# A change to a kernel

A Trainium2 kernel in raw Bass. Each change is traced through the code before it is run; then its result is given, and at the end why.

## The inputs

From the reference program:

~~~python
D_MODEL = 1024
BATCH = 1
SEQ = 512
DEPTH = 2
CTX_LEN = 256
GRID_W = 64
EPS = 1e-6
A_WIDTH = D_MODEL // 4
A_HEADS = 4
A_HEAD_DIM = A_WIDTH // A_HEADS
CHUNK = 128
B_WIDTH = D_MODEL // 2
B_HEADS = 4
B_V_DIM = B_WIDTH // B_HEADS
B_QK_DIM = B_V_DIM // 2
ROPE_AXIS_DIM = B_QK_DIM // 2
ROPE_THETA = 10000.0
Q_BLOCK = 128
C_WIDTH = D_MODEL // 4
C_CONV = 31
MIX_WIDTH = A_WIDTH + B_WIDTH + C_WIDTH
QK_COLS = B_HEADS * 2 * B_QK_DIM
COL_A = 0
COL_Q = COL_A + 2 * A_WIDTH
COL_K = COL_Q + QK_COLS
COL_V = COL_K + QK_COLS
COL_C = COL_V + B_WIDTH
IN_COLS = COL_C + 2 * C_WIDTH
D_FF = ((8 * D_MODEL // 3 + 127) // 128) * 128
FFN_CONV = 3
F32 = jnp.float32
HEAD_DIM = 64
A_HEADS_2 = 8
A_KV_HEADS = 2
A_GROUP = A_HEADS_2 // A_KV_HEADS
B_HEADS_2 = 8
NA_ROWS = 8
NA_COLS = 16
MLA_HEADS = 16
MLA_Q_LORA = 768
MLA_KV_LORA = 256
MLA_NOPE_DIM = 64
MLA_ROPE_DIM = 32
MLA_V_DIM = 64
D_FF_2 = 2816
CONV_WIDTH = 3
N_MOD = 6
DEEPNORM_ALPHA = (2 * DEPTH) ** 0.25
def setup_inputs(seed=0):
    out = dict(first_inputs(seed))
    for name, value in second_inputs(seed + 1).items():
        if name != "x":
            out[name + "_2"] = value
    return out
def setup_inputs(seed=0):
    import zlib
    import numpy as np
    out = dict(_drawn_inputs(seed))
    spreads = {}
    factors = {'ln_v_g': 3.447,
     'ln_v_b': 7.989,
     'b_s': 7.976,
     'q_norm_g': 6.572,
     'k_norm_g': 6.123,
     'subln_g': 2.703,
     'conv_b': 8.0,
     'ln_c_g': 4.355,
     'ln_c_b': 8.0,
     'ffn_conv_b': 5.193,
     'ctx_2': 8.0,
     'c_ctx_2': 4.069,
     'l0_q_gain_2': 8.0,
     'l0_k_gain_2': 8.0,
     'l0_rpb_2': 6.536,
     'l0_ln1_b_2': 2.817,
     'l0_conv_b_2': 8.0,
     'l0_ln2_b_2': 2.819,
     'l1_cq_gain_2': 8.0,
     'l1_ckv_gain_2': 8.0,
     'l1_w_uq_2': 5.805,
     'l1_ln1_b_2': 2.945,
     'l1_conv_b_2': 36.073,
     'l1_ln2_b_2': 2.876}
    for name, (base, spread) in spreads.items():
        noise = np.random.default_rng([zlib.crc32(name.encode()), seed]).standard_normal(out[name].shape)
        drawn = base * np.exp(spread * noise) if base else spread * noise
        out[name] = __import__('jax').numpy.asarray(drawn.astype(out[name].dtype))
    for name, factor in factors.items():
        out[name] = (out[name] * factor).astype(out[name].dtype)
    return out
~~~

## The kernel

This version passes the check below. Parts that the changes do not touch are left out, as marked.

~~~python
import math
from contextlib import ExitStack, contextmanager
import numpy as np
import concourse.bass as bass
from concourse import mybir
ALU = mybir.AluOpType
ACT = mybir.ActivationFunctionType
AX = mybir.AxisListType
F32 = mybir.dt.float32
F32R = mybir.dt.float32r
P = 128
D = 1024
DC = D // P
# ... lines 14 to 19 left out
HFF = FFC // 2
KMAX = HFF
# ... lines 22 to 65 left out
        self.t0 = None
# ... lines 67 to 69 left out
def build(nc, d, out):
    lin = []
    def add(*a, **k):
        x = Linear(*a, **k)
        x.t0 = sum(y.n for y in lin)
# ... lines 75 to 125 left out
    with ctx:
        base = nc.sbuf_base
        arena = ctx.enter_context(nc.sbuf_tensor("arena", [P, (nc.sbuf_usable_end - base - 64) // 4], F32))
        at = [(base + 31) // 32 * 32]
        def place(name, shape, dt=F32, offset=None):
            nbytes = 4 * int(np.prod(shape[1:]))
            if offset is None:
                offset = at[0]
                at[0] += (nbytes + 31) // 32 * 32
            return nc.alloc_sbuf_tensor_at(name, shape, dt, offset=offset)
        def bank(name):
# ... lines 137 to 142 left out
        BIG = place("BIG", [P, 22 * TOK])
        big = lambda c: BIG[:, c * TOK:(c + 1) * TOK]
        MH = place("MH", [P, HFF, TOK], F32R, big0)
        ML = place("ML", [P, HFF, TOK], F32R, big0 + HFF * TOK * 4)
        CQH = place("CQH", [P, 6, LAT], F32R, big0)
# ... lines 148 to 154 stand in the diff
        pt0 = at[0]
        PT = place("PT", [P, NTC, LAT])
        vt0 = at[0]
        VT = place("VT", [P, NTC, 512])
        TMP = [place(f"TMP{i}", [P, TOK]) for i in range(3)]
        CST = place("CST", [P, CONST_COLS])
# ... lines 161 to 166 left out
        LAM = place("LAM", [P, 8])
# ... lines 168 to 170 left out
        IDENT, BONES = CST[:, 0:128], CST[:, 128:130]
# ... lines 172 to 209 left out
        EXR = [place(f"EXR{i}", [P, TOK], F32, r0 + 6 * LAT * 4 + (3 + i) * TOK * 4) for i in range(3)]
        VV = HHF[:, 0:3, LAT:TOK]
        QRP = [HLF[:, 2 * i:2 * i + 2, LAT:TOK] for i in range(2)]
        VTP = [X[:, 3 * i:3 * i + 3, LAT:TOK] for i in range(2)]
        assert 12 * LAT * 4 + 4 * TOK * 4 + 6 * LAT * 4 + 6 * TOK * 4 <= 22 * TOK * 4
# ... lines 215 to 222 stand in the diff
        class S:
            hi_ready = sem("hi_ready")
            lo_ready = sem("lo_ready")
            tile_done = sem("tile_done")
            tile_free = sem("tile_free")
# ... lines 228 to 236 left out
            dve_step = sem("dve_step")
# ... lines 238 to 267 left out
            turned = sem("turned")
# ... lines 269 to 280 left out
            mix_ready = sem("mix_ready")
            s_done = sem("s_done")
            max_ready = sem("max_ready")
            exp_done = sem("exp_done")
# ... lines 285 to 292 stand in the diff
            sig_done = sem("sig_done")
            conv_done = sem("conv_done")
            ffn_conv = sem("ffn_conv")
            ffn_silu = sem("ffn_silu")
# ... lines 297 to 323 left out
        class Walk:
# ... lines 325 to 328 left out
            def seen(self, sem, n=1, lag=0):
                self.taken[sem] = self.taken.get(sem, 0) + n
                return max(self.taken[sem] - lag, 0)
            def one(self, sem, at=None):
                if at is None:
                    self.made[sem] = self.made.get(sem, 0) + 1
                    at = self.made[sem]
                self.last = (sem, at)
                return 1
        PARAMS = {}
        for li, L in enumerate(layers):
# ... lines 340 to 388 left out
        def tiles(x, body):
# ... lines 390 to 395 left out
        def attention_groups(L):
            blk, l = L["blk"], L["l"]
            halves = [slice(0, 64), slice(64, 128)]
            groups = []
            seqs = [(0, LAT, 0, NTC)] + ([(LAT, CTX, LAT // P, CTX // P)] if l == 0 else [])
            def add_group(kind, seq, **k):
                q0, nq, j0, nj = seq
# ... lines 403 to 409 left out
            elif l == 0:
                slots = ["T0", "T1", 5, "H4", "H5", "H6"]
                for p in range(4):
                    for seq in seqs:
                        add_group("plain", seq, slots=slots, maps=[(big(p), big(4) if p // 2 == e else KSW, halves[e]) for e in range(2)],
                                  v=[lambda j, p=p: VTG[:, j, 64 * (p // 2):64 * (p // 2) + 64]] * 2, rows=halves, dst=p)
                for p in range(4):
                    for seq in seqs:
                        add_group("plain" if seq[0] else "near", seq, pair=p,
                                  slots=[0, 1] + ([5 + p, 9 + p] if p else ["H7", "L7"]) + ["T0", "T1", "T2", 5],
                                  maps=[(big(6 + p), big(10 + p), halves[e]) for e in range(2)],
                                  v=[lambda j, c=64 * (2 * p + e): VTB[:, j, c:c + 64] for e in range(2)], rows=halves, dst=4 + p)
            else:
                slots = ["T0", "T1", "T2", "E0", "E1", "E2"]
                for p in range(8):
# ... lines 425 to 436 stand in the diff
                    self.steps += [(G, [u]) for u in range(NTC - 2)] if G["nq"] == LAT else [(G, [0, 1])]
                self.n = len(self.steps) + self.lag + 1
# ... lines 439 to 448 stand in the diff
                    count["act"] += act
                    count["dve"] += dve
                    r.update(act_done=count["act"], dve_done=count["dve"])
                    read.append((count["act"], count["dve"]))
                    return r
                def turn_v(p):
                    return [new("v", True, False, pair=p, j0=j0, nj=nj) for j0, nj in ((0, 4), (4, 2))]
                self.first = turn_v(0) if self.mla else []
                self.rounds = []
                for n in range(self.n):
                    m, c = n - self.lag, n - self.lag - 1
                    rr = []
                    if 0 <= m < len(self.steps):
                        G, blocks = self.steps[m]
                        chunks = [(e, j, b) for e in range(len(G["v"])) for j in range(G["nj"]) for b in range(len(blocks))]
                        size = 3 if len(chunks) == 6 else 4
                        parts = [chunks[k:k + size] for k in range(0, len(chunks), size)]
                        for k, part in enumerate(parts):
                            on_dve = k == 0 or k == 2 and m % 2 == 0
                            rr.append(("p", not on_dve, on_dve, dict(step=m, chunks=part)))
                    if 0 <= c < len(self.steps) and self.closes(c):
                        rr.insert(2, ("o", True, not self.diff, dict(step=c)))
                    rr = [new(kind, a, d, **k) for kind, a, d, k in rr]
                    for r in rr:
                        if r["kind"] == "p":
                            for e in range(2):
                                if self.diff or any(f == e for f, _, _ in r["chunks"]):
# ... lines 476 to 483 stand in the diff
            def closes(self, n):
                return self.steps[n][1][-1] % 2 == 1
            def side(self, n, e):
                return 2 * (self.base["steps"] + n) + e
            def sides_end(self):
# ... lines 489 to 494 stand in the diff
            def slot_turned(self, n, e):
                m = n - len(self.steps[n][0]["slots"]) // 2
                return self.turned[m, e] if m >= 0 else 0
            def half_of(self, n):
                return self.base["halves"] + sum(self.closes(m) for m in range(n))
            def ring_cols(self, n):
                blocks = self.steps[n][1]
                at = 256 * (self.half_of(n) % 2) + P * (blocks[0] % 2)
                return slice(at, at + P * len(blocks))
            def out_cols(self, n):
                G, blocks = self.steps[n]
                at = G["q0"] + P * (blocks[-1] - 1)
                return slice(at, at + 256)
            def scores(self, n, e, b=0):
                G, blocks = self.steps[n]
                nk = G["nj"] * P
# ... lines 511 to 514 left out
            def probs(self, n, e, b=0):
                G, blocks = self.steps[n]
                nk = G["nj"] * P
                ex = self.slot(n, e)
                if self.mla:
                    return ex[:, 0:nk].rearrange("p (h k) -> p h k", h=2)
                return ex[:, b * nk:(b + 1) * nk]
# ... lines 522 to 524 left out
        def sum_col(n, e, b=0, k=1):
            at = 8 + 4 * (n % 2) + 2 * e + b
            return ATT[:, at:at + k]
        def inverse_col(n, e, b=0, k=1):
            at = 16 + 4 * (n % 4) + 2 * e + b
            return ATT[:, at:at + k]
# ... lines 531 to 538 stand in the diff
            out = []
            for e in range(2):
                k = [i for i, c in enumerate(r["chunks"]) if c[0] == e]
                if k:
                    out.append((e, sorted({r["chunks"][i][1] for i in k}), k[0]))
# ... lines 544 to 547 left out
        def _(sp):
            w = Walk(sp)
            def load(x, j, t):
                slot = t % 2
# ... lines 552 to 562 left out
                for c, m in pieces:
                    sp.dma_start(RAW[slot][:, 0:x.kc, at:at + m], rows[:, :, c:c + m]).then_inc(S.slab_landed[slot], 16)
# ... lines 565 to 577 left out
            for li, L in enumerate(layers):
# ... lines 579 to 586 left out
                sp.wait_ge(S.tile_done, L["w_out"].t0 + 1)
# ... lines 588 to 598 left out
        def _(pool):
# ... lines 600 to 625 left out
                                   QR[p // 2][64 * (p % 2):64 * (p % 2) + 64, :].rearrange("p (a n) -> p a n", a=2))\
                        .then_inc(S.qrp_landed[p % 2], 16)
            def attention(A):
                if A.mla:
                    for p in range(2):
# ... lines 631 to 644 stand in the diff
                        load_bias(G["pair"] + 1)
                    if A.mla and n % 4 == 1 and 1 <= n // 4 < 7:
                        p = n // 4 + 1
                        pool.wait_ge(S.hd_ready, p // 2 + 1)
                        pool.wait_ge(S.s_done, A.side(4 * (p - 1), 0))
# ... lines 650 to 660 left out
            for li, L in enumerate(layers):
                blk, l = L["blk"], L["l"]
                if li:
# ... lines 664 to 666 left out
                    if blk == 1 and l == 0:
                        up = layers[li - 1]["ffn"][1][0]
                        pool.wait_ge(S.tile_done, up.t0 + up.n)
# ... lines 670 to 672 left out
                    pool.wait_ge(S.tile_done, dn.t0 + dn.n)
# ... lines 674 to 709 left out
        def _(pe):
# ... lines 711 to 713 left out
            def mm(o, a, b, start, stop):
                return pe.matmul(o, a, b, start=start, stop=stop)
            def tile(t, kc, toks, hi, lo, out=None):
                slot = t % 2
# ... lines 718 to 778 left out
            def turn_tokens(j0, n, first):
                pe.wait_ge(S.x_landed[j0 > 0], 16 * first)
                rs_read()
                for j in range(j0, j0 + n):
                    if before := w.seen(S.in_copied, 1, 2):
                        pe.wait_ge(S.in_copied, before)
# ... lines 785 to 792 left out
            def norm(groups, toks, center, chunk, full=True, summed=False):
                rs_read()
                def statistics(n, grp):
                    e, cols, _ = norm_cols(n, toks, full)
                    if before := w.seen(S.std_ready, 1, 1):
                        pe.wait_ge(S.std_ready, before)
# ... lines 799 to 818 left out
                def broadcast(n):
                    e, _, rs = norm_cols(n, toks, full)
                    pe.wait_ge(S.rs_ready, w.seen(S.rs_ready))
                    if before := w.seen(S.rs_free, 1, 1):
                        pe.wait_ge(S.rs_free, before)
# ... lines 824 to 834 left out
            def turn_chunks(batches):
                rs_read()
                for b in batches:
                    if before := w.seen(S.turn_free, 1, 2):
                        pe.wait_ge(S.turn_free, before)
# ... lines 840 to 843 left out
                    last.then_inc(S.turned, w.one(S.turned))
# ... lines 845 to 847 left out
            def rope(chunks):
                pe.wait_ge(S.rope_landed, 48 * (li + 1))
                for c in chunks:
                    pe.wait_ge(S.rope_in, w.seen(S.rope_in))
                    if before := w.seen(S.rot_free, 1, 1):
                        pe.wait_ge(S.rot_free, before)
                    mm(AUX[:, 0:LAT], ROT[:], big(c)[:, 0:LAT], True, True).then_inc(S.rot_done, w.one(S.rot_done))
            def attention(A, L):
# ... lines 856 to 859 left out
                        pe.wait_ge(S.pt_dve, r["bank_dve"])
                def turn(r):
                    bank_free(r)
                    bank = turn_bank(r)
# ... lines 864 to 878 stand in the diff
                            j = r["j0"] + k
                            last = pe.transpose(bank[:, k * P:(k + 1) * P], VV[:, j // 2, P * (j % 2):P * (j % 2) + P], IDENT)
                    last.then_inc(S.t_done, 1)
                def scores(n, part):
                    G, blocks = A.steps[n]
                    ring = 2 if A.mla else 3
                    at = G["q0"] + blocks[0] * P
                    for e in range(2):
                        if part == 0 and A.side(n, e) >= ring:
                            pe.wait_ge(S.exp_done, A.side(n, e) - ring + 1)
                    if not A.mla:
                        for e in range(2):
                            qt, kt, rows = G["maps"][e]
                            ps = PS[(2 * n + e) % 3]
                            nk = G["nj"] * P
# ... lines 894 to 903 left out
                    if part == 0 and u == 0:
                        pe.wait_ge(S.qrp_landed[p % 2], 32 * (p // 2 + 1))
                        pe.wait_ge(S.tile_free, L["heads"][p][1].t0 + 1)
# ... lines 907 to 919 left out
                def values(r):
                    G, blocks = A.steps[r["step"]]
                    bank_free(r)
                    pe.wait_ge(S.pt_ready, A.copied[r["step"]][0])
                    pe.wait_ge(S.pt_dve, A.copied[r["step"]][1])
# ... lines 925 to 929 left out
                    last.then_inc(S.t_done, 1)
                def step(r):
                    (values if r["kind"] == "o" else turn)(r)
# ... lines 933 to 937 left out
                for n in range(A.n):
                    rr = A.rounds[n]
                    for r in rr[:2]:
                        step(r)
                    if n in A.tiles:
# ... lines 943 to 953 stand in the diff
            pe.wait_ge(S.const_landed, 16)
            pe.wait_ge(S.ones_ready, 1)
            def turn_rows(n):
                rows = ROW_TILES[n][0]
                pe.wait_ge(S.param_landed[n % 2], rows_landed(n))
                if n:
                    pe.wait_ge(S.par_copied, n)
                pe.transpose(AUX[:, 512:512 + rows], PSTG[n % 2][0:rows, :], IDENT[0:rows, 0:rows]).then_inc(S.par_turned, w.one(S.par_turned))
            turn_rows(0)
            for li, L in enumerate(layers):
# ... lines 964 to 973 left out
                if blk == 0:
                    pe.wait_ge(S.lam_in, w.seen(S.lam_in))
                    mm(AUX[:, 0:2], ONES[0:64, 0:1].to_broadcast([64, P]), LAM[0:64, 0:2], True, True).then_inc(S.lam_done, w.one(S.lam_done))
# ... lines 977 to 1004 left out
                if blk == 0:
                    pe.wait_ge(S.tile_free, L["w_in"].t0 + 20)
# ... lines 1007 to 1016 left out
                    for c in range(2):
                        if before := w.seen(S.gate_free, 1, 1):
                            pe.wait_ge(S.gate_free, before)
# ... lines 1020 to 1033 left out
                elif l == 0:
                    pe.wait_ge(S.tile_free, L["w_in"].t0 + 18)
# ... lines 1036 to 1043 left out
                else:
                    linear(L["w_in"], HH, HL, None, S.h_ready)
                    pe.wait_ge(S.tile_free, L["w_in"].t0 + 9)
                    norm([(0, 1)], TOK, False, lambda c: RCK[:, c, :])
                    norm([range(6)], LAT, False, lambda c: RCQ[:, c, :])
                    def rotate(src, n):
# ... lines 1050 to 1052 left out
                        mm(AUX[:, at:at + LAT], ROTM[:], src, True, True).then_inc(S.rot_done, w.one(S.rot_done))
# ... lines 1054 to 1058 left out
                    for c, x in enumerate(L["heads"][0]):
                        linear(x, *((CQH, CQL) if c == 0 else (CKH, CKL)))
                        pe.wait_ge(S.tile_free, L["q_rope"].t0 + c + 1)
                        rotate(QR[c][:, :], c + 1)
                    pe.wait_ge(S.tile_free, L["q_rope"].t0 + 4)
# ... lines 1064 to 1067 left out
                pe.wait_ge(S.tile_free, L["w_out"].t0 + 8)
# ... lines 1069 to 1077 left out
                pe.wait_ge(S.tile_free, L["ffn"][1][1].t0 + 8)
# ... lines 1079 to 1081 left out
            for j in range(LAT // P):
                if before := w.seen(S.out_copied, 1, 2):
                    pe.wait_ge(S.out_copied, before)
# ... lines 1085 to 1089 left out
        def _(act):
# ... lines 1091 to 1097 left out
            def split(t, s, kc):
                slot = s % 2
                act.wait_ge(S.slab_landed[slot], 16 * slabs_of[t])
                if t >= 2:
                    act.wait_ge(S.tile_done, t - 1)
                act.activation(SPH[slot][:, 0:kc, :], RAW[slot][:, 0:kc, :], ACT.Copy).then_inc(S.hi_ready, 1)
            def split_next(t):
                split(t + 1, t + 1, kc_of[t + 1])
# ... lines 1106 to 1132 left out
            def norm(groups, toks, chunk, dim, center=False, full=True, summed=False):
                def root():
                    e, cols, std = norm_cols(w.made.get(S.std_ready, 0), toks, full)
                    if before := w.seen(S.rs_done, 1, 2):
                        act.wait_ge(S.rs_done, before)
                    act.wait_ge(*w.last)
                    act.activation(std, cols, ACT.Sqrt, scale=1.0 / dim, bias=EPSB).then_inc(S.std_ready, w.one(S.std_ready))
                for grp in groups:
# ... lines 1141 to 1158 left out
                    for c in grp:
                        if center:
                            act.wait_ge(S.centered, w.seen(S.centered))
                        if before := w.seen(S.sq_used, 1, 2):
                            act.wait_ge(S.sq_used, before)
                        slot = w.made.get(S.sq_ready, 0) % 2
# ... lines 1165 to 1179 left out
            def read_turns(dsts, n):
                for dst, cnt in dsts:
                    act.wait_ge(S.turned, w.seen(S.turned))
# ... lines 1183 to 1187 left out
            def attention(A, L):
                def read_turn(r):
                    act.wait_ge(S.t_done, r["n"] + 1)
                    bank = turn_bank(r)
                    if r["kind"] == "p":
                        m = r["step"]
                        at = A.ring_cols(m)
                        size = at.stop - at.start
                        for e, js, k in strips(r):
                            src = bank[:, k * P:k * P + len(js) * size].rearrange("p (j n) -> p j n", n=size)
                            last = act.activation(PTR[:, NTC * e + js[0]:NTC * e + js[-1] + 1, at], src, ACT.Copy)
                    elif r["kind"] == "v":
                        p, j0, nj = r["pair"], r["j0"], r["nj"]
                        last = act.activation(VTP[p % 2][:, j0 // 2:(j0 + nj) // 2, :],
                                              bank[:, 0:nj * P].rearrange("p (a n) -> p a n", n=256), ACT.Copy)
                    else:
                        c, cols = A.steps[r["step"]][0]["dst"], A.out_cols(r["step"])
                        last = act.activation(big(c)[:, cols] if A.diff else HH[:, c, cols], bank[:, 0:256], ACT.Copy)
                    last.then_inc(S.pt_ready, 1)
                def exps(n, e):
                    G, blocks = A.steps[n]
                    if G["kind"] != "near" and A.slot_turned(n, e):
                        act.wait_ge(S.t_done, A.slot_turned(n, e))
                    act.wait_ge(S.max_ready, A.side(n, e) + 1)
                    for b in range(len(blocks)):
                        ex, ps, top, total = A.probs(n, e, b), A.scores(n, e, b), top_col(n, e, b), sum_col(n, e, b)
                        if G["kind"] == "near":
                            act.activation(ex[:, 0:LAT], ex[:, 0:LAT], ACT.Exp, bias=top, accum_out=total)
                            last = act.activation(ex[:, LAT:TOK], ps[:, LAT:TOK], ACT.Exp, bias=top, accum_out=ctx_sum(n, e))
                        else:
                            last = act.activation(ex, ps, ACT.Exp, bias=top, accum_out=total)
# ... lines 1219 to 1224 stand in the diff
                    elif x.name == "k_nope":
                        act.activation(KN[p % 2][:, :], STAT[:, 0:TOK], ACT.Copy).then_inc(S.tile_free, 1)
                    else:
                        act.activation(VV, STAT[:, 0:TOK].rearrange("p (a n) -> p a n", a=3), ACT.Copy).then_inc(S.tile_free, 1)
                for r in A.first:
                    read_turn(r)
                for n in range(A.n):
                    rr = [r for r in A.rounds[n] if r["act"]]
                    early = [r for r in rr if r in A.rounds[n][:2]]
                    if n < len(A.steps):
# ... lines 1235 to 1247 stand in the diff
            act.wait_ge(S.eps_ready, 1)
            for t in range(2):
                split(t, t, kc_of[t])
            w.last = (S.hi_ready, 2)
            for li, L in enumerate(layers):
# ... lines 1253 to 1274 left out
                if blk == 0:
                    act.wait_ge(S.lam_done, w.seen(S.lam_done))
                    act.wait_ge(*w.last)
                    act.activation(LAM[:, 2:4], AUX[:, 0:2], ACT.Exp).then_inc(S.lam_exp, w.one(S.lam_exp))
# ... lines 1279 to 1424 left out
        def _(dve):
# ... lines 1426 to 1452 left out
            def sum_squares(grp, toks, chunk, dim, center):
                def add(k):
# ... lines 1455 to 1468 left out
            def reciprocal(toks, full):
                dve.wait_ge(S.std_ready, w.seen(S.std_ready))
                _, _, rs = norm_cols(w.taken[S.std_ready] - 1, toks, full)
                dve.wait_ge(*w.last)
                dve.reciprocal(rs, rs).then_inc(S.rs_ready, w.one(S.rs_ready))
# ... lines 1474 to 1494 left out
            def make_h(toks, normed, which, A, B, before=None):
# ... lines 1496 to 1500 left out
                for c in range(DC):
# ... lines 1502 to 1505 left out
                    if normed is not None:
                        dve.wait_ge(*w.last)
                        dve.tensor_tensor(t[:, 0:toks], src, normed[:, 0:toks], ALU.mult)\
                            .then_inc(S.dve_step, w.one(S.dve_step))
# ... lines 1510 to 1512 left out
                    for n, (a, k) in enumerate(sp):
                        done = S.h_mid if n == len(sp) - 1 else S.dve_step
                        dve.wait_ge(*w.last)
                        dve.tensor_scalar(t[:, a:a + k], src[:, a:a + k], A(n, c), B(n, c), ALU.mult, ALU.add)\
                            .then_inc(done, w.one(done))
# ... lines 1518 to 1525 left out
            def rope(chunks, rows=slice(0, P), tabs=(COS, SIN), src=big, at=0, tmp=TMP[0]):
                for c in chunks:
# ... lines 1528 to 1533 left out
                    dve.tensor_tensor(x, x, tabs[0][rows, 0:LAT], ALU.mult).then_inc(S.dve_step, w.one(S.dve_step))
                    dve.wait_ge(*w.last)
                    dve.tensor_tensor(x, x, tmp[rows, 0:LAT], ALU.add).then_inc(S.dve_step, w.one(S.dve_step))
            def attention(A, L):
                def read_turn(r):
                    dve.wait_ge(S.t_done, r["n"] + 1)
                    bank = turn_bank(r)
                    if r["kind"] == "p":
                        at = A.ring_cols(r["step"])
                        size = at.stop - at.start
                        for e, js, k in strips(r):
                            src = bank[:, k * P:k * P + len(js) * size].rearrange("p (j n) -> p j n", n=size)
                            last = dve.tensor_copy(PTR[:, NTC * e + js[0]:NTC * e + js[-1] + 1, at], src)
                    else:
                        dve.wait_ge(S.pt_ready, r["act_done"])
                        c, cols = A.steps[r["step"]][0]["dst"], A.out_cols(r["step"])
                        last = dve.tensor_tensor(HL[:, c, cols], bank[:, 0:256], HH[:, c, cols].bitcast(F32), ALU.subtract)
                    last.then_inc(S.pt_dve, 1)
                def maxima(n):
                    G, blocks = A.steps[n]
                    u = blocks[0]
                    if G["kind"] == "near" and u == 0:
                        dve.wait_ge(S.bias_landed[G["pair"] % 2], 64 * (G["pair"] // 2 + 1))
                    for e in range(2):
                        dve.wait_ge(S.s_done, A.side(n, e) + 1)
                        if G["kind"] == "near":
                            if A.slot_turned(n, e):
                                dve.wait_ge(S.t_done, A.slot_turned(n, e))
                            ex, ps = A.probs(n, e), A.scores(n, e)
                            b = BIAS[G["pair"] % 2][e][:, (6 - 2 * u) * 64:(6 - 2 * u) * 64 + LAT]
                            ctx_top, all_top = ATT[:, 32 + e:33 + e], ATT[:, 34 + e:35 + e]
                            dve.tensor_reduce(ctx_top, ps[:, LAT:TOK], AX.X, ALU.max).then_inc(S.dve_step, w.one(S.dve_step))
                            dve.wait_ge(*w.last)
                            dve.tensor_tensor_reduce(out=ex[:, 0:LAT], in0=ps[:, 0:LAT], in1=b, scale=1.0, scalar=ctx_top,
                                                     op0=ALU.add, op1=ALU.max, accum_out=all_top)\
                                .then_inc(S.bias_free, w.one(S.bias_free))
                            dve.wait_ge(*w.last)
                            dve.tensor_scalar(top_col(n, e), all_top, -1.0, None, ALU.mult).then_inc(S.max_ready, 1)
                        elif len(blocks) == 2:
                            nk = G["nj"] * P
                            both = PS[(2 * n + e) % 3][:, 0:2 * nk].rearrange("p (b k) -> p b k", b=2)
                            dve.tensor_reduce(top_col(n, e, 0, 2), both, AX.X, ALU.max, negate=True).then_inc(S.max_ready, 1)
# ... lines 1576 to 1612 stand in the diff
                    dve.wait_ge(*w.last)
                    dve.memset(TMP[2][:, 0:T], 0.0).then_inc(S.dve_step, w.one(S.dve_step))
                if summed:
                    dve.wait_ge(*w.last)
                    dve.memset(TMP[0][:, 0:T], 0.0).then_inc(S.dve_step, w.one(S.dve_step))
                def evac(j, t, s):
                    dve.wait_ge(S.tile_done, t + 1)
                    sp = spans(T)
                    for n, (a, k) in enumerate(sp):
# ... lines 1622 to 1625 left out
                        done = S.tile_free if last else S.dve_step
                        dve.scalar_tensor_tensor(out=xc, in0=LIN[s % 2][:, a:a + k], scalar=g, in1=xc, op0=ALU.mult, op1=ALU.add)\
                            .then_inc(done, w.one(done, t + 1 if last else None))
                    if summed:
                        done = S.mean_in if j == DC - 1 else S.dve_step
                        dve.wait_ge(*w.last)
                        dve.tensor_tensor(TMP[0][:, 0:T], TMP[0][:, 0:T], X[:, j, 0:T], ALU.add)\
                            .then_inc(done, w.one(done))
                    if squared:
                        done = S.sq_added if j == DC - 1 else S.dve_step
                        dve.wait_ge(S.sq_part, w.seen(S.sq_part))
                        dve.wait_ge(*w.last)
                        dve.tensor_tensor(TMP[2][:, 0:T], TMP[2][:, 0:T], TMP[(s - x.t0) % 2][:, 0:T], ALU.add)\
                            .then_inc(done, w.one(done))
                linear(x, evac)
            dve.memset(LAM[:], EPS).then_inc(S.eps_ready, w.one(S.eps_ready))
# ... lines 1642 to 1645 left out
            for li, L in enumerate(layers):
# ... lines 1647 to 1657 left out
                if blk == 0:
                    dve.wait_ge(*w.last)
                    dve.tensor_tensor(LAM[:, 0:1], par(li, "lq1"), par(li, "lk1"), ALU.mult)\
                        .then_inc(S.dve_step, w.one(S.dve_step))
# ... lines 1662 to 1666 left out
                    dve.tensor_tensor(LAM[:, 4:5], LAM[:, 3:4], LAM[:, 2:3], ALU.subtract)\
                        .then_inc(S.dve_step, w.one(S.dve_step))
# ... lines 1669 to 1671 left out
                    dve.tensor_scalar(LAM[:, 5:6], LAM[:, 4:5], -lam_init, None, ALU.add)\
                        .then_inc(S.dve_step, w.one(S.dve_step))
                if l == 0 or blk == 0:
                    dve.wait_ge(*w.last)
                    dve.tensor_scalar(par(li, "kg"), par(li, "kg"), 0.125, None, ALU.mult).then_inc(S.dve_step, w.one(S.dve_step))
                def modulation(raw, m0, m1, which, done):
                    part, r = PARAMS[li][0]["b"]
                    for n in range(2):
                        dve.wait_ge(*w.last)
                        dve.tensor_tensor(MOD[:, n, m0:m1], raw.rearrange("p (m v) -> p v m", v=2)[:, n, :], PCOL[:, part, r + m0:r + m1], ALU.add)\
                            .then_inc(S.dve_step, w.one(S.dve_step))
                    dve.wait_ge(*w.last)
                    for k in which:
                        for n in range(2):
                            sc = MOD[:, n, 24 * k + 8:24 * k + 16]
                            step = done if k == which[-1] and n == 1 else S.dve_step
                            dve.wait_ge(*w.last)
                            if blk == 0:
                                pt, r = PARAMS[li][0][("g1", "g2")[k]]
                                dve.scalar_tensor_tensor(out=MUL[:, k, n, :], in0=sc, scalar=1.0, in1=PCOL[:, pt, r:r + 8], op0=ALU.add, op1=ALU.mult)\
                                    .then_inc(step, w.one(step))
                            else:
                                dve.tensor_scalar(MUL[:, k, n, :], sc, 1.0, None, ALU.add).then_inc(step, w.one(step))
# ... lines 1695 to 1715 left out
                if blk == 0:
                    taps = [(k, c) for c in range(2) for k in range(CONV) ]
                    width = CONVW if l == 0 else LAT
                    def conv_steps(j):
                        if j == 0:
                            dve.wait_ge(S.bias_filled, 32)
                            dve.wait_ge(*w.last)
                            dve.memset(YP[:], 0.0).then_inc(S.dve_step, w.one(S.dve_step))
                        if j in (2, 3):
# ... lines 1725 to 1728 left out
                            for n, (a, k) in enumerate(sp):
                                o = PAD + a + (PAD if n else 0)
                                dve.wait_ge(*w.last)
                                dve.tensor_tensor(YP[:, c, o:o + k], big(16 + c)[:, a:a + k], big(18 + c)[:, a:a + k], ALU.mult)\
                                    .then_inc(S.dve_step, w.one(S.dve_step))
                        if j >= 4:
                            todo = taps[4 * (j - 4):4 * (j - 4) + 4]
                            for k, c in todo:
# ... lines 1737 to 1739 left out
                                if k == 0:
                                    dve.wait_ge(*w.last)
                                    dve.tensor_scalar(acc, y, wk, par(li, "cb", c), ALU.mult, ALU.add)\
                                        .then_inc(S.dve_step, w.one(S.dve_step))
                                else:
                                    dve.wait_ge(*w.last)
                                    dve.scalar_tensor_tensor(out=acc, in0=y, scalar=wk, in1=acc, op0=ALU.mult, op1=ALU.add)\
                                        .then_inc(S.dve_step, w.one(S.dve_step))
# ... lines 1748 to 1752 left out
                    for c in range(2):
                        sp = spans(T)
                        for n, (a, k) in enumerate(sp):
# ... lines 1756 to 1758 left out
                            done = S.mean_in if last else S.dve_step
                            dve.tensor_copy(big(16 + c)[:, a:a + k], CACC[:, c, o:o + k]).then_inc(done, w.one(done))
                    dve.wait_ge(*w.last)
                    dve.memset(SM[:, 14:15], 0.0).then_inc(S.conv_done, w.one(S.conv_done))
                    def affine(gn, bn, done):
                        def apply(grp, RS):
                            for n, c in enumerate(grp):
                                dve.wait_ge(*w.last)
                                dve.tensor_tensor(big(c)[:, 0:T], big(c)[:, 0:T], RS[:, 0:T], ALU.mult)\
                                    .then_inc(S.dve_step, w.one(S.dve_step))
                                dve.wait_ge(*w.last)
                                dve.tensor_scalar(big(c)[:, 0:T], big(c)[:, 0:T], par(li, gn, n), par(li, bn, n), ALU.mult, ALU.add)\
                                    .then_inc(done, w.one(done))
                        return apply
                    norm([(16, 17)], T, big, 256, affine("cg", "cbb", S.silu_in), True)
                    dve.wait_ge(S.tile_free, L["w_in"].t0 + 20)
# ... lines 1775 to 1785 left out
                    for c in range(2):
                        dve.wait_ge(S.gate_done, w.seen(S.gate_done))
                        nj = T // P
# ... lines 1789 to 1814 left out
                    def sub(grp, RS):
                        c = grp[0]
                        dve.wait_ge(*w.last)
                        dve.tensor_tensor(big(c)[:, 0:T], big(c)[:, 0:T], RS[:, 0:T], ALU.mult)\
                            .then_inc(S.dve_step, w.one(S.dve_step))
# ... lines 1820 to 1904 left out
                for half in range(2):
                    up, dn = L["ffn"][half]
                    f0 = half * HFF
                    def gate_or_val(j, t, s):
# ... lines 1909 to 1911 left out
                        if j % 2 == 0:
# ... lines 1913 to 1917 left out
                            for k, da, sa in ((0, 1, 0), (2, 0, 1)):
                                sp = spans(T)
                                dve.wait_ge(*w.last)
                                for n, (a, m) in enumerate(sp):
                                    last = k == 2 and n == len(sp) - 1
                                    done = S.ffn_conv if last else S.dve_step
# ... lines 1924 to 1976 left out
~~~

## The check

Each version is built for the chip and then run in the instruction-level simulator with its race detector on. The run must end, and the outputs must be finite and agree with the reference within bounds. A version can fail by a data race, a semaphore race, a deadlock, NaN or inf, wrong values, a read of memory that it has not written, or a refusal by the build. The simulator fills memory that was never written with NaN and refuses most reads of bytes that still belong to an earlier tile.

## Change 1, to the kernel above

~~~diff
--- before.py
+++ after.py
@@ -148,7 +148,6 @@
         CQL = place("CQL", [P, 6, LAT], F32R, big0 + 6 * LAT * 4)
         CKH = place("CKH", [P, 2, TOK], F32R, big0 + 12 * LAT * 4)
         CKL = place("CKL", [P, 2, TOK], F32R, big0 + 12 * LAT * 4 + 2 * TOK * 4)
-        raw0 = at[0]
         RAW = [place(f"RAW{i}", [P, KMAX, P]) for i in range(2)]
         SPH = [place(f"SPH{i}", [P, KMAX, P], F32R) for i in range(2)]
         SPL = [place(f"SPL{i}", [P, KMAX, P], F32R) for i in range(2)]
@@ -215,8 +214,6 @@
         PS = [bank(f"PS{i}") for i in range(4)]
         LIN = PS[0:2]
         STAT, AUX = PS[2], PS[3]
-        DIAG = [nc.alloc_sbuf_tensor_at(f"DIAG{i}", [P, KMAX - DC, P], F32, offset=at0 + DC * P * 4)
-                for i, at0 in enumerate((raw0, raw0 + KMAX * P * 4, raw0 + 2 * KMAX * P * 4, raw0 + 3 * KMAX * P * 4))]
         biasd = nc.dram_tensor("bias_rows", (64, 120 * 64), F32, kind="Internal").ap()
         def sem(name):
             return ctx.enter_context(nc.semaphore(name))
@@ -285,8 +282,9 @@
             t_done = sem("t_done")
             pt_ready = sem("pt_ready")
             pt_dve = sem("pt_dve")
-            r_ready = sem("r_ready")
-            diag_ready = sem("diag_ready")
+            r_pool = sem("r_pool")
+            pool_weighed = sem("pool_weighed")
+            dve_weighed = sem("dve_weighed")
             qrp_landed = [sem("qrp_landed0"), sem("qrp_landed1")]
             sub_in = sem("sub_in")
             rope_free = sem("rope_free")
@@ -425,12 +423,12 @@
                     add_group("mla", seqs[0], slots=slots, pair=p, rows=halves, dst=p,
                               v=[lambda j, p=p, e=e: VTP[p % 2][:, j // 2, P * (j % 2) + 64 * e:P * (j % 2) + 64 * e + 64] for e in range(2)])
             return groups
-        before = dict(steps=0, rounds=0, act=0, dve=0, halves=0)
+        before = dict(steps=0, rounds=0, act=0, dve=0, halves=0, pool=0, weighed=0)
         read = [(0, 0), (0, 0)]
         class Attention:
             def __init__(self, L):
                 self.diff, self.mla = L["blk"] == 0, L["blk"] == 1 and L["l"] == 1
-                self.lag = 2
+                self.lag = 3 if self.diff else 2
                 self.base = dict(before)
                 self.steps = []
                 for G in attention_groups(L):
@@ -439,10 +437,18 @@
                 self.tiles = {}
                 if self.mla:
                     for n in range(len(self.steps)):
-                        if n % 4 < 3 and n // 4 < 7:
-                            self.tiles[n] = L["heads"][n // 4 + 1][n % 4]
+                        if n % 4 > 0 and n // 4 < 7:
+                            self.tiles[n] = L["heads"][n // 4 + 1][n % 4 - 1]
                 count = dict(rounds=before["rounds"], act=before["act"], dve=before["dve"])
                 self.turned, self.copied = {}, {}
+                self.by_pool, self.by_dve = [], []
+                pool_n, dve_n = before["pool"], before["weighed"]
+                for G, _ in self.steps:
+                    pool_n += 2 if G["kind"] == "near" else 1
+                    dve_n += 0 if G["kind"] == "near" else 1
+                    self.by_pool.append(pool_n)
+                    self.by_dve.append(dve_n)
+                before.update(pool=pool_n, weighed=dve_n)
                 def new(kind, act, dve, **k):
                     r = dict(kind=kind, n=count["rounds"], act=act, dve=dve, bank_act=read[-2][0], bank_dve=read[-2][1], **k)
                     count["rounds"] += 1
@@ -476,8 +482,8 @@
                                     self.turned[m, e] = r["n"] + 1
                             self.copied[m] = r["act_done"], r["dve_done"]
                     self.rounds.append(rr)
-                    if self.mla and n < len(self.steps) and n % 4 == 3 and n // 4 < 7:
-                        self.rounds[-1] += turn_v(n // 4 + 1)
+                    if self.mla and 0 < n < len(self.steps) and n % 4 == 0:
+                        self.rounds[-1] += turn_v(n // 4)
                 self.end = dict(count)
                 before.update(steps=before["steps"] + len(self.steps), rounds=count["rounds"], act=count["act"], dve=count["dve"],
                               halves=self.half_of(len(self.steps)))
@@ -489,6 +495,8 @@
                 return self.side(len(self.steps), 0)
             def step(self, n):
                 return self.base["steps"] + n
+            def weighed_by_pool(self, n, e):
+                return e == 0 or self.steps[n][0]["kind"] == "near"
             def slot(self, n, e):
                 slots = self.steps[n][0]["slots"]
                 return SLOTS[slots[(2 * n + e) % len(slots)]]
@@ -531,8 +539,6 @@
         def ctx_sum(n, e, k=1):
             at = 36 + 2 * (n % 2) + e
             return ATT[:, at:at + k]
-        def scaled_eye(n, e, b):
-            return DIAG[2 * e + b][:, n % 3, :]
         for L in layers:
             L["attention"] = Attention(L)
         def strips(r):
@@ -631,14 +637,14 @@
                         pool.wait_ge(S.hd_ready, 1)
                         rope_pair(p)
                 for n, (G, blocks) in enumerate(A.steps):
-                    pool.wait_ge(S.r_ready, A.step(n) + 1)
-                    if n >= 3:
-                        pool.wait_ge(S.t_done, max(A.turned[n - 3, e] for e in range(2)))
+                    nk = G["nj"] * P
                     for e in range(2):
-                        for b in range(len(blocks)):
-                            r = inverse_col(n, e, b)
-                            last = pool.tensor_scalar(scaled_eye(n, e, b), IDENT, r, None, ALU.mult)
-                    last.then_inc(S.diag_ready, 1)
+                        if A.weighed_by_pool(n, e):
+                            pool.wait_ge(S.r_pool, A.by_pool[n] - (1 if G["kind"] == "near" and e == 0 else 0))
+                            for b in range(len(blocks)):
+                                ex = A.slot(n, e)[:, b * nk:(b + 1) * nk]
+                                last = pool.tensor_scalar(ex, ex, inverse_col(n, e, b), None, ALU.mult)
+                            last.then_inc(S.pool_weighed, 1)
                     if G["kind"] == "near" and blocks == [0] and G["pair"] < 3:
                         if G["pair"]:
                             pool.wait_ge(S.bias_free, 8 * G["pair"])
@@ -864,15 +870,19 @@
                     if r["kind"] == "p":
                         m = r["step"]
                         nk = A.steps[m][0]["nj"] * P
-                        pe.wait_ge(S.diag_ready, A.step(m) + 1)
+                        sides = {e for e, _, _ in r["chunks"]}
+                        if A.diff:
+                            pe.wait_ge(S.dve_weighed, A.by_dve[m])
+                        elif A.steps[m][0]["kind"] == "near":
+                            pe.wait_ge(S.pool_weighed, A.by_pool[m] - (0 if 1 in sides else 1))
+                        else:
+                            if 0 in sides:
+                                pe.wait_ge(S.pool_weighed, A.by_pool[m])
+                            if 1 in sides:
+                                pe.wait_ge(S.dve_weighed, A.by_dve[m])
                         for k, (e, j, b) in enumerate(r["chunks"]):
                             at = b * nk + j * P
-                            o = bank[:, k * P:(k + 1) * P]
-                            if A.diff:
-                                mm(o, A.slot(m, 0)[:, at:at + P], scaled_eye(m, 0, b), True, False)
-                                last = mm(o, A.slot(m, 1)[:, at:at + P], scaled_eye(m, 1, b), False, True)
-                            else:
-                                last = mm(o, A.slot(m, e)[:, at:at + P], scaled_eye(m, e, b), True, True)
+                            last = pe.transpose(bank[:, k * P:(k + 1) * P], A.slot(m, e)[:, at:at + P], IDENT)
                     else:
                         pe.wait_ge(S.tile_free, L["heads"][r["pair"]][2].t0 + 1)
                         for k in range(r["nj"]):
@@ -943,11 +953,15 @@
                         x = A.tiles[n]
                         hi, lo = (CQH, CQL) if x.kc == 6 else (CKH, CKL)
                         tile(x.t0, x.kc, x.toks[0], hi, lo, STAT)
+                    if A.mla:
+                        for r in rr[2:]:
+                            step(r)
                     if n + 1 < len(A.steps):
                         for part in range(2):
                             scores(n + 1, part)
-                    for r in rr[2:]:
-                        step(r)
+                    if not A.mla:
+                        for r in rr[2:]:
+                            step(r)
                 pe.wait_ge(S.exp_done, A.sides_end())
                 pe.wait_ge(S.pt_ready, A.end["act"])
                 pe.wait_ge(S.pt_dve, A.end["dve"])
@@ -1219,6 +1233,7 @@
                     last.then_inc(S.exp_done, 1)
                 def read_tile(n):
                     x, p = A.tiles[n], n // 4 + 1
+                    split_next(x.t0)
                     act.wait_ge(S.tile_done, x.t0 + 1)
                     if x.name == "q_nope":
                         act.activation(QN[p % 2][:, :], STAT[:, 0:LAT], ACT.Copy, scale=MLA_SCALE).then_inc(S.tile_free, 1)
@@ -1235,13 +1250,15 @@
                         exps(n, 0)
                     for r in early:
                         read_turn(r)
-                    if n in A.tiles:
-                        split_next(A.tiles[n].t0)
-                        read_tile(n)
                     if n < len(A.steps):
                         exps(n, 1)
                     for r in rr:
-                        if r not in early:
+                        if r not in early and r["kind"] != "v":
+                            read_turn(r)
+                    if n in A.tiles:
+                        read_tile(n)
+                    for r in rr:
+                        if r["kind"] == "v":
                             read_turn(r)
                 act.wait_ge(S.pt_ready, A.end["act"])
                 w.last = (S.exp_done, A.sides_end())
@@ -1576,37 +1593,69 @@
                         else:
                             dve.tensor_reduce(top_col(n, e), A.scores(n, e), AX.XY if A.mla else AX.X, ALU.max, negate=True)\
                                 .then_inc(S.max_ready, 1)
-                def inverses(n):
+                def invert(n, e):
                     G, blocks = A.steps[n]
                     k = len(blocks)
-                    dve.wait_ge(S.exp_done, A.side(n, 1) + 1)
-                    total = sum_col(n, 0, 0, 4).rearrange("p (e b) -> p e b", e=2)[:, :, 0:k]
-                    inverse = inverse_col(n, 0, 0, 4).rearrange("p (e b) -> p e b", e=2)[:, :, 0:k]
+                    dve.wait_ge(S.exp_done, A.side(n, e) + 1)
+                    total, inverse = sum_col(n, e, 0, k), inverse_col(n, e, 0, k)
                     if G["kind"] == "near":
-                        dve.tensor_tensor(total[:, :, 0], total[:, :, 0], ctx_sum(n, 0, 2), ALU.add).then_inc(S.dve_step, w.one(S.dve_step))
+                        dve.tensor_tensor(total, total, ctx_sum(n, e), ALU.add).then_inc(S.dve_step, w.one(S.dve_step))
                         dve.wait_ge(*w.last)
+                    done = S.r_pool if A.weighed_by_pool(n, e) else S.dve_step
+                    dve.reciprocal(inverse, total).then_inc(done, w.one(done))
+                def weigh(n):
+                    G, blocks = A.steps[n]
+                    nk, k = G["nj"] * P, len(blocks)
+                    invert(n, 1)
+                    if G["kind"] == "near":
+                        return
+                    dve.wait_ge(*w.last)
                     if A.diff:
-                        dve.reciprocal(inverse, total).then_inc(S.dve_step, w.one(S.dve_step))
-                        dve.wait_ge(*w.last)
-                        dve.tensor_scalar(inverse_col(n, 1, 0, k), inverse_col(n, 1, 0, k), LAM[:, 5:6], None, ALU.mult).then_inc(S.r_ready, 1)
-                    else:
-                        dve.reciprocal(inverse, total).then_inc(S.r_ready, 1)
+                        dve.tensor_scalar(inverse_col(n, 1, 0, k), inverse_col(n, 1, 0, k), LAM[:, 5:6], None, ALU.mult)\
+                            .then_inc(S.dve_step, w.one(S.dve_step))
+                        return
+                    for b in range(k):
+                        ex = A.slot(n, 1)[:, b * nk:(b + 1) * nk]
+                        last = dve.tensor_scalar(ex, ex, inverse_col(n, 1, b), None, ALU.mult)
+                    last.then_inc(S.dve_weighed, 1)
+                def subtract_maps(n):
+                    G, blocks = A.steps[n]
+                    nk = G["nj"] * P
+                    dve.wait_ge(*w.last)
+                    dve.wait_ge(S.pool_weighed, A.by_pool[n])
+                    for b in range(len(blocks)):
+                        p0, p1 = (A.slot(n, e)[:, b * nk:(b + 1) * nk] for e in range(2))
+                        last = dve.scalar_tensor_tensor(out=p0, in0=p1, scalar=inverse_col(n, 1, b), in1=p0, op0=ALU.mult, op1=ALU.add)
+                    last.then_inc(S.dve_weighed, 1)
                 maxima(0)
                 for n in range(A.n):
                     rr = [r for r in A.rounds[n] if r["dve"]]
                     early = [r for r in rr if r in A.rounds[n][:2]]
                     if 1 <= n <= len(A.steps):
-                        inverses(n - 1)
+                        weigh(n - 1)
                     for r in early:
                         read_turn(r)
+                    if A.mla:
+                        for r in rr:
+                            if r not in early:
+                                read_turn(r)
                     if n in A.tiles:
                         t = A.tiles[n].t0
                         split(t + 1, (t + 1) % 2, kc_of[t + 1])
+                    if n < len(A.steps):
+                        if A.mla:
+                            invert(n, 0)
                     if n + 1 < len(A.steps):
                         maxima(n + 1)
-                    for r in rr:
-                        if r not in early:
-                            read_turn(r)
+                    if n < len(A.steps):
+                        if not A.mla:
+                            invert(n, 0)
+                    if A.diff and 1 <= n <= len(A.steps):
+                        subtract_maps(n - 1)
+                    if not A.mla:
+                        for r in rr:
+                            if r not in early:
+                                read_turn(r)
                 w.last = (S.pt_dve, A.end["dve"])
             def residual(x, which, T, summed=False, squared=False):
                 if squared:
~~~

### Trace

1. Hunks in order.
- `raw0`, `DIAG` and `scaled_eye` go; these were aliases over RAW and SPH.
- `r_ready` and `diag_ready` are replaced by `r_pool`, `pool_weighed` and `dve_weighed`.
- `lag` becomes 3 for diff. MLA `tiles` move from n%4 in 0..2 to n%4 in 1..3. `by_pool` and `by_dve` are new counts.
- `turn_v` moves from n%4==3 to n%4==0 with n>0.
- Pool scales `A.slot` in place in SBUF.
- PE transposes the slots into `turn_bank`; for MLA, `rr[2:]` comes before `scores(n + 1)`.
- ACT runs `read_tile` later, with `split_next` inside it, and the "v" reads last.
- DVE gains `invert`, `weigh`, `subtract_maps` and a new loop order.

2. Do the counts agree? A plain step adds 1 to `r_pool`, `pool_weighed` and `dve_weighed` (from `weigh`, or from `subtract_maps` for diff). A near step adds 2, 2 and 0. `by_pool` adds 2 or 1 and `by_dve` adds 0 or 1, which matches. For near e=0, Pool waits `by_pool[n] - 1`, the value after `invert(n, 0)`. Each semaphore has one producing engine, so every wait value names one increment.

3. Operands. Pool's `tensor_scalar` touches a slot and ATT, both in SBUF as far as the names show; the `SLOTS` definition is left out. `pe.transpose` of fp32 with `IDENT` writes fp32 to PSUM. The Trainium skill, "PSUM — Partial Sum Buffer", states that transposes write the input dtype, and 128 fp32 columns fit a bank. Slot names such as "H4" and "L7" suggest F32R storage, and their view is not printed.

4. Same-engine neighbours on DVE. In `weigh`, `dve.wait_ge(*w.last)` follows `invert(n, 1)`, whose `done` is `S.dve_step`, so the pointer scalar is complete before use. In `subtract_maps(n-1)`, `w.last` is `r_pool` from `invert(n, 0)`, and at n = len(steps) it is the LAM multiply. DVE's queue is in order and the increment fires at completion, so the multiply is covered. `p0`, written by Pool, is covered by `pool_weighed >= by_pool[n]`.

5. Sums and inverses. `sum_col` has period 2. `exps(n+2, e)` waits on `max_ready` from `maxima(n+2)`, issued in DVE trip n+1 after `weigh(n)`. `inverse_col` has period 4. `invert(n+4, 0)` follows `exps(n+4, 0)`, which waits on `slot_turned`. With 6 slots that is step n+1, whose transposes follow Pool's work on step n+1 and so step n. Near steps have 8 slots; `maxima(n+4)` waits for step n turned, which closes the case.

6. Can lag 3 deadlock for diff? The diff slot list is left out. With 6 slots, `exps(n, 0)` needs `turned[n-3]`, which lies in round n. Diff has one `v` and six chunks in two parts, so `rr` is p0 (DVE), p1 (ACT), then o, and `turned` points at p1. PE runs `rr[:2]` before its scores. p1 needs `bank_free` for the read two rounds back, which is "o" of round n-1, read in ACT trip n-1, and `dve_weighed` from `subtract_maps(n-3)` in DVE trip n-2. Both precede `exps(n, 0)` with no cycle, if the list has six or more entries.

7. Plain GQA, lag 2. Round n is p0 (DVE), p1 (ACT), o or p2. PE round n needs `weigh(n-2)` from DVE trip n-1 and Pool's step n-2 from `invert(n-2, 0)` in trip n-2. DVE trip n reads p0, then `maxima(n+1)` needs `scores(n+1)`, which needs `exp_done` from ACT trip n. ACT's early read of p1 is available first. No cycle forms. For near steps, `maxima(n+1)` waits on step n-3, turned in round n-1.

8. MLA order. Twelve chunks give three parts, so round n is p0, p1, [o], p2, plus two "v" rounds at n%4==0. Step c = n-3 closes at odd c, so n is even. Round 4 is p0 (DVE), p1 (ACT), o (both), p2 (DVE, m=2), v0, v1.
- PE: p0, p1, then o needs the p0 read and the copies of step 1 from round 3.
- p2 needs ACT's p1 read, which follows `exps(4, 0)`; its scores came in trip 3.
- v0 needs the o reads. ACT reads o after `exps(4, 1)`, whose max came from DVE trip 3. DVE reads o after `pt_ready`.
- v1 needs DVE's p2 read, issued before `invert(4, 0)`.
- `scores(5)` follows, then `maxima(5)`.

In round 5, `tile` needs slab t split. ACT's `split_next` for t+1 follows its p2 read (m=3, odd), and PE reaches p2 after `tile`. The slab for t was split by the preceding tile's `split_next`. DVE's `split(t + 1)` follows ACT's high half, and `weigh(4)` for round 6 comes in trip 5 before it. The chain runs forward.

9. Are the head tiles ready when scores need them? Pair 1 has q_nope at n=1, k_nope at n=2 and v at n=3. `scores(4)` is issued in PE trip 3 and waits on `tile_free >= L["heads"][p][1].t0 + 1`, the k_nope copy from ACT trip 2, which follows q_nope's. `turn_v(1)` at n=4 waits on the v tile's `tile_free` from trip 3. The last tiles are n=25..27 for pair 7, and `turn_v(7)` runs at n=28.

10. Does the moved `turn_v` overwrite live data?
- `VTP[p % 2]` written at round 4p held pair p-2. Its last values round closes step 4p-5 at round 4p-2. ACT's write waits `t_done` for the "v" round, later on PE, and matmuls complete in program order per the Trainium skill, "TensorE: Matmul & The Clock Gate".
- Pair p's first values round closes step 4p+1 and waits `pt_ready >= copied[4p+1][0]`, a count from round 4p+3 that includes the "v" copies of round 4p.
- `VV` is rewritten at n=4p+3, after `tile_done` of a PE tile issued later than the round 4p transposes.
- `QN[1]` for pair 3 is written at n=9, after `scores(7)` of pair 1 in trip 6.

11. STAT reuse. The tile at n=2 overwrites STAT, which ACT reads in trip 1. The wait inside PE `tile` is left out. From printed lines: PE trip 2 runs p0 and p1 first. p1 needs only the read of round 1's last entry, and rounds 0 and 1 are empty, so bank waits give nothing. p0 of round 2 needs `dve_weighed` or `pool_weighed` for step 0, which follows `exps(0, ·)` only. Before the change, `scores(2)` in trip 1 waited on `exps(1, 1)`, which ACT issued after `read_tile`; now `read_tile(1)` comes after `exps(1, 1)`. `split_next` for tile t+1 precedes the STAT copy, so `hi_ready` does not cover it. DVE's low half does not either. Only a `tile_free` wait inside `tile` orders PE's next write after ACT's copy, and that line is not printed. For ordinary tiles on `LIN[s % 2]` a lag of two would serve, whereas `out=STAT` needs a lag of one.

12. Weighing. No count mismatch, illegal printed operand or wait cycle turned up. The riskiest access is PE's next head tile into STAT against ACT's `read_tile` copy. The printed cover for it is gone, and the deciding lines in `tile` are left out. The `out` argument exists for these STAT tiles, so no fault is shown by the printed code. The riskiest new access that is fully printed is the in-place scaling of slots, closed by `pe.wait_ge(S.pool_weighed, ...)` and `pe.wait_ge(S.dve_weighed, ...)`. The forecast is a pass, with a STAT race or a build refusal on slot dtype as the remaining risks.

Verdict before the run: it passes the check (chance of passing: 57 in 100).

### Result

The version passed the check. It also gave the right result on a Trainium2 chip.

## Why change 1 passed

A near version failed with a data race:

~~~text
RaceCondition: Single-core race (core 0)
READ(ATT_79) without proper synchronization with prior op WRITE(ATT_79) which is DVE instruction #236, but this READ is only synchronized with DVE instructions through #235.
Prior Instruction I-27744 : DVE TensorScalarPtr wait:S[dve_step]>=119 out=[dt.float32@ATT_79_set+18:[[48, 128], [1, 1]]] in=[dt.float32@ATT_79_set+18:[[48, 128], [1, 1]], dt.float32@LAM_77_set+5:[[8, 128], [1, 1]]] op0=AluOpType.mult reverse0=False op1=AluOpType.bypass reverse1=False apply_transpose=False is_tensor_scalar_addr=False is_scalar_tensor_tensor=False is_tensor_tensor_scan=False negate_second_output=False  update:S[dve_step]++1
[cut]
~~~

From that version to this one:

~~~diff
--- before.py
+++ after.py
@@ -1622,4 +1622,5 @@
                     G, blocks = A.steps[n]
                     nk = G["nj"] * P
+                    dve.wait_ge(*w.last)
                     dve.wait_ge(S.pool_weighed, A.by_pool[n])
                     for b in range(len(blocks)):
~~~

The weak place is on DVE in the diff layers. `weigh` multiplies `inverse_col(n, 1, 0, k)` by `LAM[:, 5:6]`, and `subtract_maps` reads it as a pointer scalar, `scalar=inverse_col(n, 1, b)`.

The wait on `S.pool_weighed` does not cover that write: Pool's work follows `invert(n, 0)`, issued a trip earlier. The added `dve.wait_ge(*w.last)` does. Inside the loop it names the `r_pool` increment of the next step's `invert`, issued after the multiply. On the last trip it names the multiply's own `dve_step`.

The near version lacks that line. Its prior instruction I-27744 writes ATT+18 using LAM+5. Since 16 + 4·0 + 2·1 + 0 = 18, this is `inverse_col(n, 1, 0)` with n%4 = 0, likely step 0. The reader is likely the `scalar_tensor_tensor`. It is synchronized through #235, likely the reciprocal that `weigh` waits on before the multiply, #236.

The deciding rule, which the message bears out: on DVE a read after write needs a wait or an explicit drain that reaches the writer. The Trainium skill, "VectorE: DVE Perf Modes", agrees that such a scalar can be read stale, but reports that one intervening DVE op removed the effect. Here `maxima`, `invert` or an early `read_turn` lies between, so the detector is stricter than that measurement. The near version on a chip: not run.

The trace in hindsight. Step 4 decided it, naming `w.last` in `subtract_maps` for loop trips and the last trip; step 12 ranked other accesses riskier.

Step 6, "which is "o" of round n-1", holds only when that round closes a step; otherwise, from round 4 on, the entry is p1 of round n-1, also read in ACT trip n-1. Its "six chunks in two parts" fits one-block latent steps; a two-block context step with one `v`, if the left-out diff groups hold any, has four chunks and so only p0. Step 7, "o or p2", holds for latent steps only on rounds that close no step: twelve chunks give p0, p1, p2 always, and a closing round has o as well. In step 11, rounds 0 and 1 are empty, so the entry p1 of round 2 waits for is the second `v` of `turn_v(0)`, which ACT reads before its trips; the step's conclusion stands.

Steps 3 (`SLOTS`), 6 (diff slots, one `v`) and 11 (waits in `tile`) rested on left-out lines. The result settles their outcomes, not those lines: the build accepted the slot operands, the run ended, and no STAT race was reported, likely through a wait inside `tile`.

To carry over. When a change splits a DVE write of a per-partition scalar and its DVE read into separate helpers, check that a wait before the read names the writer or a later DVE instruction on every trip, the last included. Of DVE's own earlier writes, a wait on another engine covers only those that engine itself had waited for, directly or through another engine.
